# A change to a kernel

A Trainium2 kernel in raw Bass. Each change is traced through the code before it is run; then its result is given, and at the end why.

## The inputs

From the reference program:

~~~python
D_MODEL = 1024
BATCH = 1
SEQ = 512
DEPTH = 1
SSD_EXPAND = 2
D_INNER = SSD_EXPAND * D_MODEL
SSD_HEAD_DIM = 64
SSD_HEADS = D_INNER // SSD_HEAD_DIM
SSD_GROUPS = 8
SSD_STATE = 128
SSD_CONV = 5
SSD_CHUNK = 128
CONV_DIM = D_INNER + 2 * SSD_GROUPS * SSD_STATE
ATTN_HEAD_DIM = 64
ATTN_Q_HEADS = D_MODEL // ATTN_HEAD_DIM
ATTN_KV_HEADS = 4
ATTN_WIDTH = ATTN_Q_HEADS * ATTN_HEAD_DIM
KV_WIDTH = ATTN_KV_HEADS * ATTN_HEAD_DIM
WINDOW = 128
BLOCK = 128
N_BUCKETS = 32
MAX_DISTANCE = 128
D_FF = 4 * D_MODEL
EPS = 1e-6
IN_SPLITS = (D_INNER, CONV_DIM, 2 * SSD_HEADS, ATTN_WIDTH, KV_WIDTH, KV_WIDTH, 2 * D_MODEL)
N_IN = sum(IN_SPLITS)
DEPTH_2 = 2
N_A_LAYERS = DEPTH_2 // 2
N_B_LAYERS = DEPTH_2 - N_A_LAYERS
CHUNK = 128
A_WIDTH = 2 * D_MODEL
A_GROUPS = 8
A_GROUP_CH = A_WIDTH // A_GROUPS
HEAD_DIM = 64
N_Q_HEADS = D_MODEL // HEAD_DIM
N_KV_HEADS = 4
Q_PER_KV = N_Q_HEADS // N_KV_HEADS
B_WIDTH = N_Q_HEADS * HEAD_DIM
KV_WIDTH_2 = N_KV_HEADS * HEAD_DIM
def setup_inputs(seed=0):
    out = dict(first_inputs(seed))
    for name, value in second_inputs(seed + 1).items():
        if name != "x":
            out[name + "_2"] = value
    return out
def setup_inputs(seed=0):
    import zlib
    import numpy as np
    out = dict(_drawn_inputs(seed))
    spreads = {}
    factors = {'attn_sink': 8.0, 'a_ln_g_2': 3.626, 'a_ln_b_2': 8.0}
    for name, (base, spread) in spreads.items():
        noise = np.random.default_rng([zlib.crc32(name.encode()), seed]).standard_normal(out[name].shape)
        drawn = base * np.exp(spread * noise) if base else spread * noise
        out[name] = __import__('jax').numpy.asarray(drawn.astype(out[name].dtype))
    for name, factor in factors.items():
        out[name] = (out[name] * factor).astype(out[name].dtype)
    return out
~~~

## The kernel

This version passes the check below. Parts that the changes do not touch are left out, as marked.

~~~python
from contextlib import ExitStack
import math
import numpy as np
import concourse.bass as bass
from concourse import mybir
F32 = mybir.dt.float32
FR = mybir.dt.float32r
ALU = mybir.AluOpType
ACT = mybir.ActivationFunctionType
AX = mybir.AxisListType
P = 128
TOK = 512
NT = TOK // P
DM = 1024
KT = DM // P
NCOL = 512
DI = 2048
G = 8
R = 4
HP = 64
GW = R * HP
NH = G * R
NQ = 16
# ... lines 24 to 36 stand in the diff
                  ("conv_w", 160), ("conv_b", 32), ("d_skip", 32), ("a_log", 64), ("dt_bias", 64),
                  ("sink1", 16), ("sink2", 16), ("b_s", 8), ("b_gate", 16)):
    PC[_name] = _n
    _n += _w
# ... lines 41 to 45 left out
        self.eng, self.sem, self.n, self.i, self.n0, self.per = eng, sem, 0, None, 0, 0
# ... lines 47 to 62 left out
def two_blocks(nc, d, out):
    ctx = ExitStack()
    with ctx:
        map_start = (nc.sbuf_base + 31) // 32 * 32
        def at(name, offset, shape, dt=F32):
            return nc.alloc_sbuf_tensor_at(name, shape, dt, offset=map_start + offset)
        def sem(name):
            return ctx.enter_context(nc.semaphore(name))
        KB = 1024
        A0, B0, W0, RAW0, X0, R0, C0 = 0, 32 * KB, 96 * KB, 128 * KB, 144 * KB, 160 * KB, 198 * KB
        a_hi = at("a_hi", A0, [P, KT, TOK], FR)
        a_lo = at("a_lo", A0 + 16 * KB, [P, KT, TOK], FR)
# ... lines 75 to 87 left out
        small = at("small", c_at + 4 * KB + 512, [P, 80])
# ... lines 89 to 93 left out
        def col(name, i, n=1):
            return par[:, PC[name] + i:PC[name] + i + n]
# ... lines 96 to 171 left out
        y_hi = [[at(f"y_hi{j}_{k}", o + k * w, [P, TOK], FR) for k in range(4)]
                for j, (o, w) in enumerate(((B0 + 24 * KB, 2 * KB), (R0 + 16 * KB, 2 * KB), (B0 + 34 * KB, 8 * KB)))]
        y_lo = [[at(f"y_lo{j}_{k}", o + k * w, [P, TOK], FR) for k in range(4)]
                for j, (o, w) in enumerate(((B0 + 32 * KB, 8 * KB), (R0 + 24 * KB, 2 * KB), (B0 + 36 * KB, 8 * KB)))]
        g_even = at("g_even", B0 + 24 * KB, [P, 4, TOK])
        g_odd = at("g_odd", R0, [P, 4, TOK])
        gs = {n: [at(f"gs{n}_{part}", B0 + (8 * i + 4 * h) * KB, [P, 4, 2 * P], FR) for h, part in enumerate(("hi", "lo"))]
              for i, n in enumerate((1, 2, 4))}
        gu = at("gu", R0, [P, NT, NCOL])
        sz2 = at("sz2", R0 + 8 * KB, [P, NT, NCOL])
        ln_g = at("ln_g", R0 + 16 * KB, [P, DI])
        ln_b = at("ln_b", R0 + 24 * KB, [P, DI])
        wsT = at("wsT", R0 + 32 * KB, [P, G, P])
        junk2 = at("junk2", B0 + 24 * KB, [P, DI])
        ws_cur = at("ws_cur", R0 + 36 * KB, [P, 2, P])
        class Spare:
            def __init__(self, name, hi, lo):
                self.tiles_hi = [at(f"{name}_hi{k}", o, [P, NCOL], FR) for k, o in enumerate(hi)]
                self.tiles_lo = [at(f"{name}_lo{k}", o, [P, NCOL], FR) for k, o in enumerate(lo)]
            def hi(self, k):
                return self.tiles_hi[k][:, :]
            def lo(self, k):
# ... lines 194 to 199 left out
        mb = [ctx.enter_context(nc.psum_tensor(f"main{m}", [P, 512], F32)) for m in range(4)]
# ... lines 201 to 203 left out
        raw_landed = [sem(f"raw_landed{q}") for q in range(4)]
        hi_done = sem("hi_done")
        lo_done = sem("lo_done")
        step_done = sem("step_done")
        bank_full = sem("bank_full")
        bank_free = sem("bank_free")
        def one_up(count):
            return count + 1
        def load_quarter(eng, p, q, skipped=0):
            if isinstance(p, int):
                src = d["w_stream"][p - skipped, q]
            else:
                src = d["w_stream"][bass.ds(p - skipped, 1), q].rearrange("o p n -> p (o n)")
            eng.dma_start(raw[:, 2 * q:2 * q + 2, :].rearrange("p k n -> p (k n)"), src) \
               .then_inc(raw_landed[q], 16)
        def make_hi(eng, p, k, first=False):
# ... lines 220 to 224 left out
        def make_lo(eng, p, k):
            eng.wait_ge(hi_done, p * 8 + k + 1)
            eng.tensor_tensor(w_lo[:, k, :], raw[:, k, :], w_hi[:, k, :].bitcast(F32),
                              ALU.subtract).then_inc(lo_done, 1)
# ... lines 229 to 242 left out
        def main_step(eng, p, k, act_hi, act_lo, feature_major, og, first=True, last=True, free_wait=True,
                      before=None, after=None):
# ... lines 245 to 264 left out
        def part_step(eng, p, k, act_hi, act_lo, feature_major, og, part, first=True, last=True, spare=None):
# ... lines 266 to 287 left out
        def wait_full(eng, p, og, m):
            if m < 3:
                eng.wait_ge(bank_full, og * 3 + m + 1)
            else:
                eng.wait_ge(step_done, p * 8 + 8)
        slot_landed = [sem(f"slot_landed{m}") for m in range(NT)]
# ... lines 294 to 336 left out
            def at(self, i):
                return i % KT, slice(i // KT * 2 * P, i // KT * 2 * P + 2 * P)
# ... lines 339 to 363 left out
        class RowNorm:
# ... lines 365 to 392 left out
            def root(self, m):
                return small[:, self.s + m:self.s + m + 1]
# ... lines 395 to 404 left out
        minus_half = small[:, 0:1]
# ... lines 406 to 551 left out
        class Attention:
# ... lines 553 to 557 left out
            def span(self, c):
                lo = max(c - 1, 0)
                hi = min(c + (1 if self.w == 384 else 0), NT - 1)
                return lo, hi - lo + 1, (lo - (c - 1)) * P
            def act_take_kv(self, eng, p, og):
                for m in range(4):
                    wait_full(eng, p, og, m)
                    dst = kt_sb[:, m, :] if m < 2 else vt_sb[:, m - 2, :]
# ... lines 566 to 597 left out
            def dve_take_q(self, eng, j, ms):
                for m in ms:
                    for half in range(2):
                        rows, other = slice(half * HP, half * HP + HP), slice(HP - half * HP, 2 * HP - half * HP)
                        eng.wait_ge(q_hi, j * 8 + (self.b * 8 + 2 * m + half + 1))
                        lo = eng.scalar_tensor_tensor(self.q_hl[half][other, m, :], mb[m][rows, :], self.q_scale(j, half * 4 + m),
                                                      self.q_hl[half][rows, m, :].bitcast(F32), ALU.mult, ALU.subtract)
                    lo.then_inc(bank_free, 1)
            def pe_logits(self, eng, j, t, c, og):
# ... lines 607 to 624 left out
                lo, nb, off = self.span(c)
# ... lines 626 to 632 left out
            def pe_turn_p(self, eng, j, t, c):
                n = j * 32 + (self.b * 32 + t * 4 + c)
                lo, nb, off = self.span(c)
# ... lines 636 to 642 left out
            def pe_values(self, eng, j, t, c):
                half = t // 4
                n = j * 32 + (self.b * 32 + t * 4 + c)
                lo, nb, off = self.span(c)
# ... lines 647 to 658 left out
            def dve_logits(self, eng, j, t, cs=range(NT)):
                for c in cs:
                    n = j * 32 + (self.b * 32 + t * 4 + c)
                    lo, nb, off = self.span(c)
# ... lines 663 to 668 left out
                    bias, scale = (bias8[:, t], -1.0) if self.w == 384 else (dist, self.slope(j, t))
# ... lines 670 to 682 left out
            def act_exp(self, eng, j, t, cs):
# ... lines 684 to 689 left out
                for c in cs:
                    lo, nb, off = self.span(c)
# ... lines 692 to 715 left out
            def act_turned(self, eng, j, t, cs=range(NT)):
                for c in cs:
                    n = j * 32 + (self.b * 32 + t * 4 + c)
                    lo, nb, off = self.span(c)
# ... lines 720 to 782 left out
        norm2 = RowNorm(2, None, junk, 12)
# ... lines 784 to 910 left out
            def add(m):
                if m < 3:
                    res.dve_wait_gain(dve, m)
                res.dve_add_one(dve, m)
                res.wait_new(dve, m)
# ... lines 916 to 964 left out
        ln_landed, ws_landed, ws_masked = sem("ln_landed"), sem("ws_landed"), sem("ws_masked")
        v_mean, v_sq, v_ms, v_rs, v_norm = sem("v_mean"), sem("v_sq"), sem("v_ms"), sem("v_rs"), sem("v_norm")
        sp_full, sp_y = sem("sp_full"), sem("sp_y")
        yt_turned, yt_hi, yt_ready = sem("yt_turned"), sem("yt_hi"), sem("yt_ready")
# ... lines 969 to 971 left out
        def ao(k):
# ... lines 973 to 985 left out
        def x_landing(c):
            return 16 * (c + 2 + (c > 2))
        pair_sum = sem("pair_sum")
        pair_full = sem("pair_full")
        taken = [sem(f"taken{j}") for j in range(7)]
        g_sum, g_hi, g_ready = sem("g_sum"), sem("g_hi"), sem("g_ready")
        v_fn, uz_fn = sem("v_fn"), sem("uz_fn")
        f_sum, set_hi, set_ready = sem("f_sum"), sem("set_hi"), sem("set_ready")
        x_kept = sem("x_kept")
        FROM_A, FROM_C, FROM_B, FROM_D = 0, 4, 8, 12
        PAIR_SRC = (FROM_A, FROM_C, FROM_A, FROM_D, FROM_B, FROM_A, FROM_C)
        SUM3, SUM2, SUM4, SUM1 = 0, 2, 4, 6
# ... lines 998 to 1004 stand in the diff
            return raw_x[:, i:i + n, :] if i < 8 else raw[:, i - 8:i - 8 + n, :]
        def pair_hi(eng, c, t):
            base, j, kk = 8 * P_PAIR[c], t // 4, t % 4
            if kk % 2 == 0:
                if PAIR_SUM[j] is None:
                    if PAIR_SRC[j] < 8:
                        eng.wait_ge(slot_landed[PAIR_SRC[j] // 2 + kk // 2], x_landing(c))
                    else:
# ... lines 1013 to 1019 stand in the diff
            eng.wait_ge(hi_done, base + t + 1)
            eng.tensor_tensor(w_lo[:, t % 8, :], pair_tile(t // 4, t % 4)[:, 0, :], w_hi[:, t % 8, :].bitcast(F32),
                              ALU.subtract).then_inc(lo_done, 5 if t == 27 else 1)
        block = ctx.enter_context(nc.Block())
        @block.sync
        def _(sp):
            for m in range(NT):
                sp.wait_ge(slot_landed[m], 16)
            for q in range(4):
                load_quarter(sp, 0, q)
            for semaphore in (logits, biased, values, exp_done, den_done, p_in, att_out, f_ready, sp_y, yt_turned, yt_ready, z_gate, sp_full):
                sp.sem_inc(semaphore, 1)
            with sp.Fori(1, P_IN[2] + 1) as p:
                for q in range(4):
                    sp.wait_ge(lo_done, (p - 1) * 8 + 2 * q + 2)
                    load_quarter(sp, p, q)
            def load_pair(c, i):
                to = raw_x[:, 2 * i:2 * i + 2, :] if i < 4 else raw[:, 2 * i - 8:2 * i - 6, :]
                sp.dma_start(to.rearrange("p k n -> p (k n)"), d["w_pairs"][c, i]).then_inc(slot_landed[i] if i < 4 else side_landed[i % 2], 16)
            def load_x(m):
                sp.dma_start(x_res[:, m, :], x_dram[m]).then_inc(slot_landed[m], 16)
            sp.wait_ge(op1.turned, 2 * KT)
            sp.wait_ge(norm_sq, 2 * NT)
            for m in range(NT):
                res1.wait_new(sp, m)
                sp.dma_start(x_dram[m], x_res[:, m, :]).then_inc(x_kept, 16)
            sp.wait_ge(x_kept, 16 * NT)
# ... lines 1047 to 1059 stand in the diff
                def next_raw(q):
# ... lines 1061 to 1071 stand in the diff
                for i in range(2):
                    sp.wait_ge(lo_done, base + 22 + 2 * i)
                    x_slot(c, i)
                    next_raw(2 + i)
                for i in range(2, 4):
                    sp.wait_ge(lo_done, base + 22 + 2 * i)
                    x_slot(c, i)
                if c < 2:
# ... lines 1080 to 1085 stand in the diff
                            sp.wait_ge(lo_done, (p - 1) * 8 + 2 * q + 2)
                            load_quarter(sp, p, q, 12)
                    sp.wait_ge(op2.turned, 2 * KT)
                    sp.wait_ge(norm_sq, 3 * NT)
                    for m in range(NT):
                        res2.wait_new(sp, m)
                        sp.dma_start(x_dram[m], x_res[:, m, :]).then_inc(x_kept, 16)
                    sp.wait_ge(x_kept, 32 * NT)
                    for i in range(4):
                        load_pair(3, i)
# ... lines 1096 to 1102 stand in the diff
            sp.wait_ge(stored, 16 * NT)
        @block.gpsimd
        def _(pool):
            pool.memset(minus_half, -0.5).then_inc(half_set, 1)
# ... lines 1107 to 1161 left out
            for c in range(3):
# ... lines 1163 to 1165 left out
                for t in range(28):
                    pair_lo(pool, c, t)
            with pool.Fori(P_IN[7], P_V) as p:
                for k in range(KT):
                    make_lo(pool, p, k)
# ... lines 1171 to 1183 stand in the diff
            pool_turn(pool, res3, norm3, P_KV2, spare3)
            with pool.Fori(P_KV2 + 1, NPAN) as p:
                for k in range(KT):
                    make_lo(pool, p, k)
# ... lines 1188 to 1190 left out
        def _(act):
            ch = Chain(act, act_chain)
            def hi(p, ks=range(KT), first=False):
                for k in ks:
                    make_hi(act, p, k, first)
            def load(dst, src, signal):
                act.dma_start(dst, src).then_inc(signal, 16)
# ... lines 1198 to 1236 left out
            def centre(g, taken, pair):
                two = TILES[2 * pair:2 * pair + 2]
                act.wait_ge(bank_free, taken + (max(two) + 1))
                for m in two:
                    act.activation(u_acc[:, m, :], u_raw[:, m, :], ACT.Identity, bias=par[:, bass.ds(g * 4 + (PC["conv_b"] + m), 1)],
                                   scale=par[:, bass.ds(g * 20 + (PC["conv_w"] + m * 5 + 2), 1)]).then_inc(centred, 1)
# ... lines 1243 to 1302 left out
            def ssd_act(gp, half):
# ... lines 1304 to 1326 left out
                taken = gp * 12 + (4, 12)[half]
# ... lines 1328 to 1515 left out
            left, right = slice(0, 2 * P), slice(2 * P, 4 * P)
            def split_g(count, dst, src):
                act.wait_ge(g_sum, count)
                act.activation(dst, src, ACT.Copy).then_inc(g_hi, 1)
            def pair_his(c, t0, t1):
                for t in range(t0, t1):
                    pair_hi(act, c, t)
            def wait_product(c, j, q):
                if q == 0:
                    act.wait_ge(pair_full, 7 * c + j + 1)
                else:
                    act.wait_ge(step_done, 8 * P_PAIR[c] + 4 * j + 4)
            pair_his(3, 0, 1)
            split_g(4, gs[2][0][:, :, :], g_odd[:, :, right])
            split_g(5, gs[1][0][:, :, :], g_even[:, :, left])
            pair_his(3, 1, 3)
            split_g(6, gs[4][0][:, :, :], g_odd[:, :, left])
            pair_his(3, 3, 7)
            for m in range(NT):
                take_v(1, m)
            pair_his(3, 7, 8)
            act.wait_ge(step_done, 8 * (P_V + 1) + 8)
            split_g(3, a_hi[:, 0:4, right], g_even[:, :, right])
            def v_gelu(j, n, half):
                act.wait_ge(taken[j], 8)
                for q in range(2):
                    m = 2 * half + q
                    v = vv[:, m, n * NCOL:(n + 1) * NCOL]
                    act.activation(v, v, ACT.Gelu_apprx_tanh, scale=norm2.root(m),
                                   accum_out=small[:, 64 + n * 4 + m:65 + n * 4 + m]).then_inc(v_fn, 1)
# ... lines 1546 to 1561 stand in the diff
                               accum_out=small[:, 60 + m:61 + m]).then_inc(v_sq, 1)
# ... lines 1563 to 1572 stand in the diff
                for q in range(2):
                    m = 2 * half + q
                    act.activation(dst[:, m, :], dst[:, m, :], func, scale=norm2.root(m)).then_inc(uz_fn, 1)
# ... lines 1576 to 1628 stand in the diff
            for k in range(7):
                hi(P_A2O + 1, [k])
                for t in TURN_AT.get(k, ()):
                    y_round(3, t)
# ... lines 1633 to 1671 left out
        def _(pe):
            def panel(p, og, operand, feature_major, ready=None, first=True, last=True, free_wait=True, aux=None, k_off=0):
                for k in range(KT):
                    if ready is not None:
                        pe.wait_ge(*ready(k))
                    h, l = operand(k + k_off)
                    main_step(pe, p, k, h, l, feature_major, og, first, last, free_wait)
                    if aux is not None:
                        aux(k)
# ... lines 1681 to 1721 left out
            for k in range(KT):
                pe.wait_ge(op0.ready, k + 1)
                both, first = wdt[:, k, :, :].rearrange("p a h -> p (a h)"), wdt[:, k, 0, :]
# ... lines 1725 to 1800 left out
            for n in range(2):
                for kp in range(2):
                    def under(k, n=n, kp=kp):
# ... lines 1804 to 1807 left out
                    panel(P_SSD + 2 * n + kp, O_SSD + n, fo, True, ready=lambda k, kp=kp: (op_y.ready, 8 * kp + k + 1),
                          first=(kp == 0), last=(kp == 1), k_off=8 * kp, aux=under)
# ... lines 1810 to 1830 left out
            def heads(att, op, j, p, og):
                for t in range(KT):
                    def before(m):
# ... lines 1834 to 1852 left out
            for k in range(KT):
                if k == 0:
                    main_step(pe, P_GA, k, *ao(k), True, O_GA, before=before_ga, after=after_ga)
                else:
                    main_step(pe, P_GA, k, *ao(k), True, O_GA)
            pe.wait_ge(att_out, one_up(NQ))
            panel(P_GA + 1, O_GA + 1, ao, True, aux=lambda k: op_o1.pe(pe, [2 * k, 2 * k + 1]) if k < 4 else None)
            panel(P_AO, O_AO, bo, True, ready=lambda k: (op_o1.ready, k + 1))
# ... lines 1861 to 1867 stand in the diff
                    pe.wait_ge(lo_done, base + t + 1)
                    if kk == 0 and j >= 2:
                        pe.wait_ge(taken[j - 2], 2 * c + 2)
                    if kk == 0 and before is not None:
# ... lines 1872 to 1877 stand in the diff
                                           skip_group_check=not begin)
                        if q == 0 and kk == 3:
                            mm.then_inc(pair_full, 1)
                    mm.then_inc(step_done, 5 if t == 27 else 1)
                    if at_tile is not None:
                        at_tile(t)
            def set_tile(c, part, rows):
                def operand(kk, cols):
                    pe.wait_ge(set_ready, 16 * c + 4 * part - 4 + kk + 1)
# ... lines 1887 to 1890 left out
            def pair_chunk(c):
# ... lines 1892 to 1897 left out
                pair_product(c, 6, set_tile(c, 2, 1))
            def a_tile(k0, rows):
                return lambda kk, cols: tuple(x[:, k0 + kk, rows * 2 * P + cols.start:rows * 2 * P + cols.stop] for x in (a_hi, a_lo))
# ... lines 1901 to 1909 stand in the diff
                pair_product(c, 2, g_tile(2), None, at_tile)
                pair_product(c, 3, g_tile(4), None, at_tile)
                if c == 3:
                    pe.wait_ge(g_ready, 4)
                pair_product(c, 4, a_tile(0, 1), None, at_tile)
                pair_product(c, 5, g_tile(1), None, at_tile)
                pair_product(c, 6, a_tile(4, 1), None, at_tile)
            def fm(k):
                s_hi, s_lo = set1 if k < 4 else set2
                return s_hi[:, k % 4, :], s_lo[:, k % 4, :]
            head_panel(op1, res1, P_IN[0], O_MLP, ao, True, spare1, root_of=norm1)
# ... lines 1921 to 1926 left out
            pe.wait_ge(taken[5], 6)
            pe.wait_ge(taken[6], 6)
# ... lines 1929 to 1932 left out
            def gmlp_under(j):
                def aux(k):
                    if k == 0:
                        pe.wait_ge(v_norm, (2, 2, 4, 4)[j] * NT)
                        pe.wait_ge(ws_masked, j + 1)
                        pe.wait_ge(yt_ready, one_up(j * 4))
                        pe.wait_ge(sp_y, one_up(j * 4))
                    for c in MIX_AT.get(k, ()):
                        for g2 in range(2):
                            x = pe.matmul(ab[c][:, g2 * GW:(g2 + 1) * GW], ws_cur[:, g2, :], vv[:, c, j * NCOL + g2 * GW:j * NCOL + g2 * GW + GW],
                                          start=True, stop=True)
                        x.then_inc(sp_full, 1)
                    for t in TURN_AT.get(k, ()):
                        if t == 0:
                            pe.wait_ge(sp_y, one_up(j * 4 + 4))
                        if t >= 2:
                            pe.wait_ge(yt_ready, one_up(j * 4 + t - 1))
                        for c in range(NT):
# ... lines 1951 to 1965 stand in the diff
                under(k)
            panel(P_A2O + 1, O_A2O, yo, False, first=False, ready=lambda k: (yt_ready, one_up(8 + k + 1)), k_off=8)
            panel(P_A2O + 2, O_A2O + 1, yo, False, last=False)
# ... lines 1969 to 1998 left out
        def _(dve):
# ... lines 2000 to 2227 left out
            left, right = slice(0, 2 * P), slice(2 * P, 4 * P)
# ... lines 2229 to 2241 left out
            def w_sum3(c, h):
                dve.wait_ge(side_landed[h], 32 * (c + 1))
                b, dd = raw[:, 2 * h:2 * h + 2, :], raw[:, 4 + 2 * h:6 + 2 * h, :]
                dve.tensor_tensor(b, dd, b, ALU.subtract).then_inc(pair_sum, 1)
            def w_sum2(c, h):
                dve.wait_ge(pair_sum, 8 * c + SUM3 + h + 1)
                dve.wait_ge(lo_done, 8 * P_PAIR[c] + 2 * h + 2)
                a = raw_x[:, 2 * h:2 * h + 2, :]
                dve.tensor_tensor(a, a, raw[:, 2 * h:2 * h + 2, :], ALU.add).then_inc(pair_sum, 1)
# ... lines 2251 to 2341 left out
            dve.wait_ge(step_done, 8 * P_V)
            dve.wait_ge(op2.ready, 2 * KT)
            dve.tensor_tensor(g_even[:, :, :], a_hi[:, 0:4, :].bitcast(F32), a_lo[:, 0:4, :].bitcast(F32), ALU.add).then_inc(g_sum, 1)
            dve.tensor_tensor(g_odd[:, :, :], a_hi[:, 4:8, :].bitcast(F32), a_lo[:, 4:8, :].bitcast(F32), ALU.add).then_inc(g_sum, 1)
            dve.wait_ge(g_sum, 2)
            dve.tensor_tensor(g_even[:, :, right], g_even[:, :, left], g_even[:, :, right], ALU.subtract).then_inc(g_sum, 1)
            dve.wait_ge(g_sum, 3)
            dve.tensor_tensor(g_odd[:, :, right], g_odd[:, :, right], g_even[:, :, right], ALU.subtract).then_inc(g_sum, 1)
            dve.wait_ge(g_sum, 4)
            dve.tensor_tensor(g_even[:, :, left], g_odd[:, :, right], g_even[:, :, left], ALU.add).then_inc(g_sum, 1)
            dve.tensor_tensor(g_odd[:, :, left], g_odd[:, :, left], g_odd[:, :, right], ALU.subtract).then_inc(g_sum, 1)
# ... lines 2353 to 2365 stand in the diff
            take_product(3, 0, v_out(0, 2), False)
            w_sum1(3, 0)
            take_product(3, 1, v_out(0, 2), True)
            w_sum1(3, 1)
# ... lines 2370 to 2377 stand in the diff
                dve.wait_ge(bank_free, 4 * (O_V + 2))
                dve.wait_ge(v_fn, 6)
                dve.wait_ge(taken[6], 8)
                s4 = [small[:, 64 + 4 * n:68 + 4 * n] for n in range(4)]
                ch(dve.tensor_tensor(s4[0], s4[0], s4[1], ALU.add))
                ch(dve.tensor_tensor(s4[2], s4[2], s4[3], ALU.add))
                ch(dve.tensor_tensor(s4[0], s4[0], s4[2], ALU.add))
                dve.tensor_scalar(small[:, 16:20], s4[0], -1.0 / DI, None, ALU.mult).then_inc(v_mean, 1)
            def v_ready():
                dve.wait_ge(v_sq, NT)
                v = small[:, 60:64]
                dve.tensor_scalar(v, v, 1.0 / DI, EPS, ALU.mult, ALU.add).then_inc(v_ms, 1)
            def v_norm_cols(c0):
                c = slice(c0, c0 + 2 * NCOL)
                for m in range(NT):
                    part = vv[:, m, c]
                    ch.count(dve.scalar_tensor_tensor(part, part, small[:, 16 + m:17 + m], ln_g[:, c], ALU.add, ALU.mult))
                for m in range(NT):
                    ch.wait(NT - 1 - m)
                    part = vv[:, m, c]
                    dve.scalar_tensor_tensor(part, part, small[:, 60 + m:61 + m], ln_b[:, c], ALU.mult, ALU.add).then_inc(v_norm, 2)
            def mask_ws(j):
                if j:
                    dve.wait_ge(sp_full, one_up(j * 4))
                dve.tensor_tensor(ws_cur[:, :, :], wsT[:, 2 * j:2 * j + 2, :], mask_u.unsqueeze(1).broadcast_to((P, 2, P)), ALU.mult).then_inc(ws_masked, 1)
# ... lines 2403 to 2410 stand in the diff
                    ch.wait(0)
                    dve.tensor_tensor(sz2[:, c, :], sz2[:, c, :], gu[:, c, :], ALU.mult).then_inc(sp_y, 1)
            def y_rest(j, ks):
# ... lines 2414 to 2457 stand in the diff
            dve.wait_ge(step_done, 8 * P_KV2 + 8)
            dve.wait_ge(dist_landed, 16)
            for j in range(2):
                att2.dve_take_k(dve, j)
                att2.dve_query(dve, ch, j, op_o2 if j else None)
                def take_z(m):
                    wait_full(dve, j * 2 + (P_QZ + 1), j * 2 + (O_QZ + 1), m)
                    dve.tensor_copy(zt[:, m, :], mb[m][:, :]).then_inc(bank_free, 1)
# ... lines 2466 to 2501 left out
def weight_stream(w):
    win = w["w_in"][0]
    panels = []
    def add(m, rows=0):
        m = m[rows:rows + DM]
        panels.append(m.reshape(4, 2, P, NCOL).transpose(0, 2, 1, 3).reshape(4, P, 2 * NCOL))
# ... lines 2508 to 2510 left out
    def col(m, i, n=NCOL):
        return m[:, i:i + n]
# ... lines 2513 to 2533 left out
    for i in range(8):
        add(col(w["w_mlp_in"][0], i * NCOL))
    for n in range(2):
        add(col(w["w_mlp_out"][0], n * NCOL), 3 * DM)
# ... lines 2538 to 2543 stand in the diff
    add(np.concatenate([w["w_k_2"], w["w_v_2"]], axis=1))
    b_in = w["b_w_in_2"][0]
    for j in range(2):
        add(q_cols(b_in[:, 0:1024], j))
        add(col(b_in, 1024 + j * NCOL))
    for n in range(2):
        add(col(w["b_w_out_2"][0], n * NCOL))
    assert len(panels) == NSTREAM
    return np.stack(panels)
# ... lines 2553 to 2559 stand in the diff
              for n in (0, NCOL) for r in (0, NCOL)]
    return np.concatenate(blocks)
def packed_params(w):
# ... lines 2563 to 2599 left out
~~~

## The check

Each version is built for the chip and then run in the instruction-level simulator with its race detector on. The run must end, and the outputs must be finite and agree with the reference within bounds. A version can fail by a data race, a semaphore race, a deadlock, NaN or inf, wrong values, a read of memory that it has not written, or a refusal by the build. The simulator fills memory that was never written with NaN and refuses most reads of bytes that still belong to an earlier tile.

## Change 1, to the kernel above

~~~diff
--- before.py
+++ after.py
@@ -24,13 +24,13 @@
 EPS = 1e-6
 NEG = -1.0e30
 P_X0, P_Z, P_KV, P_SSD, P_QG, P_GA, P_AO, P_WO = 0, 2, 12, 13, 17, 21, 23, 25
-P_MLP, P_V, P_UZ, P_A2O, P_KV2, P_QZ, P_BO, NPAN = 27, 49, 55, 71, 75, 76, 80, 82
+P_MLP, P_V, P_UZ, P_A2O, P_KV2, P_QZ, P_BO, NPAN = 27, 49, 55, 69, 73, 74, 78, 80
 P_IN = (27, 28, 29, 34, 35, 40, 41, 46)
-P_PAIR = (30, 36, 42, 51, 55, 59, 63, 67)
+P_PAIR = (30, 36, 42, 51, 57, 61, 65)
 P_OUT = 47
-NSTREAM = 50
+NSTREAM = 52
 O_X0, O_Z, O_KV, O_SSD, O_QG, O_GA, O_AO, O_WO = 0, 2, 12, 13, 15, 19, 21, 23
-O_MLP, O_V, O_A2O, O_KV2, O_QZ, O_BO = 25, 35, 37, 39, 40, 44
+O_MLP, O_V, O_UZ, O_A2O, O_KV2, O_QZ, O_BO = 25, 35, 37, 39, 41, 42, 46
 PC = {}
 _n = 0
 for _name, _w in (("pre_mix", 8), ("pre_mlp", 8), ("a_pre", 8), ("kv_norm", 8), ("b_pre", 8), ("ssd_norm", 16),
@@ -998,7 +998,7 @@
         PAIR_SUM = (None, None, SUM2, None, SUM3, SUM1, SUM4)
         NEAR, FAR, LOW, HIGH = (ab[0], ab[1]), (ab[2], ab[3]), (mb[0], mb[1]), (mb[2], mb[3])
         def bank_pair(c, j):
-            x, z = (NEAR, FAR) if c < 4 else ((LOW, HIGH) if c % 2 == 0 else (HIGH, LOW))
+            x, z = (NEAR, FAR) if c < 4 else ((HIGH, LOW) if c % 2 == 0 else (LOW, HIGH))
             return x if j % 2 == 0 else z
         def pair_tile(j, kk, n=1):
             i = PAIR_SRC[j] + kk
@@ -1013,7 +1013,7 @@
                         eng.wait_ge(side_landed[kk // 2], 32 * (c + 1))
                 else:
                     eng.wait_ge(pair_sum, 8 * c + PAIR_SUM[j] + kk // 2 + 1)
-            eng.wait_ge(step_done, base + t - (15 if c > 3 and 4 <= t < 8 else 7))
+            eng.wait_ge(step_done, base + t - (15 if c > 4 and 4 <= t < 8 else 7))
             eng.activation(w_hi[:, t % 8, :], pair_tile(j, kk)[:, 0, :], ACT.Copy).then_inc(hi_done, 5 if t == 27 else 1)
         def pair_lo(eng, c, t):
             base = 8 * P_PAIR[c]
@@ -1047,13 +1047,13 @@
             for i in range(4):
                 load_pair(0, i)
             def x_slot(c, i):
-                if c in (2, 7):
+                if c in (2, 6):
                     load_x(i)
                 else:
                     load_pair(c + 1, i)
-            for c in range(8):
+            for c in range(7):
                 base = 8 * P_PAIR[c]
-                if c < 4:
+                if c < 5:
                     for q in range(4):
                         sp.wait_ge(lo_done, base - 8 + 2 * q + 2)
                         load_pair(c, 4 + q)
@@ -1061,11 +1061,14 @@
                     if c < 3:
                         sp.sem_inc(raw_landed[q], 64)
                         load_quarter(sp, P_IN[2 * c + 3], q, 4 * c + 4)
-                    elif c < 7:
+                    elif c == 3:
+                        sp.sem_inc(raw_landed[q], 64)
+                        load_quarter(sp, P_UZ, q, 16)
+                    elif c < 6:
                         load_pair(c + 1, 4 + q)
                     else:
-                        sp.sem_inc(raw_landed[q], 320)
-                        load_quarter(sp, P_A2O, q, 32)
+                        sp.sem_inc(raw_landed[q], 192)
+                        load_quarter(sp, P_A2O, q, 28)
                 for q in range(2):
                     sp.wait_ge(lo_done, base + 18 + 2 * q)
                     next_raw(q)
@@ -1080,6 +1083,10 @@
                     for q in range(4):
                         sp.wait_ge(lo_done, P_IN[2 * c + 3] * 8 + 2 * q + 2)
                         load_quarter(sp, P_IN[2 * c + 3] + 1, q, 4 * c + 4)
+                if c == 3:
+                    for q in range(4):
+                        sp.wait_ge(lo_done, P_UZ * 8 + 2 * q + 2)
+                        load_quarter(sp, P_UZ + 1, q, 16)
                 if c == 2:
                     with sp.Fori(P_OUT, P_V + 2) as p:
                         for q in range(4):
@@ -1096,7 +1103,7 @@
             with sp.Fori(P_A2O + 1, NPAN) as p:
                 for q in range(4):
                     sp.wait_ge(lo_done, (p - 1) * 8 + 2 * q + 2)
-                    load_quarter(sp, p, q, 32)
+                    load_quarter(sp, p, q, 28)
             for m in range(NT):
                 res4.wait_new(sp, m)
                 sp.dma_start(out[0, m * P:(m + 1) * P, :], x_res[:, m, :]).then_inc(stored, 16)
@@ -1171,13 +1178,19 @@
             pool_turn_late(pool, res2, norm2, P_V, spare2)
             for k in range(KT):
                 make_lo(pool, P_V + 1, k)
-            for c in range(3, 8):
+            for t in range(28):
+                pair_lo(pool, 3, t)
+            for k in range(KT):
+                make_lo(pool, P_UZ, k)
+            for k in range(KT):
+                make_lo(pool, P_UZ + 1, k)
+                if k == 1:
+                    pool.wait_ge(v_ms, 1)
+                    v = small[:, 60:64]
+                    pool.tensor_tensor(v, v, minus_half.broadcast_to((P, NT)), ALU.pow).then_inc(v_rs, 1)
+            for c in range(4, 7):
                 for t in range(28):
                     pair_lo(pool, c, t)
-                    if c == 4 and t == 21:
-                        pool.wait_ge(v_ms, 1)
-                        v = small[:, 60:64]
-                        pool.tensor_tensor(v, v, minus_half.broadcast_to((P, NT)), ALU.pow).then_inc(v_rs, 1)
             with pool.Fori(P_A2O, P_KV2) as p:
                 for k in range(KT):
                     make_lo(pool, p, k)
@@ -1546,16 +1559,16 @@
             pair_his(3, 8, 18)
             v_gelu(1, 2, 0)
             pair_his(3, 18, 28)
-            pair_his(4, 0, 2)
+            hi(P_UZ, [0, 1])
             v_gelu(5, 3, 0)
             v_gelu(5, 3, 1)
-            pair_his(4, 2, 3)
+            hi(P_UZ, [2])
             for q in range(2):
                 wait_product(3, 6, q)
                 m = 2 + q
                 act.activation(vv[:, m, 2 * NCOL:3 * NCOL], bank_pair(3, 6)[q][:, :], ACT.Gelu_apprx_tanh, scale=norm2.root(m),
                                accum_out=small[:, 72 + m:73 + m]).then_inc(taken[6], 1)
-            pair_his(4, 3, 8)
+            hi(P_UZ, range(3, KT))
             def square_v(m):
                 act.wait_ge(*((v_sq, m) if m else (v_mean, 1)))
                 act.activation(junk2[:, :], vv[:, m, :], ACT.Square, bias=small[:, 16 + m:17 + m],
@@ -1563,10 +1576,10 @@
             def copy_product(c, j, dst, half):
                 for q in range(2):
                     wait_product(c, j, q)
-                    if j == 0 and c > 4:
-                        act.wait_ge(sp_y, one_up(4 * (c - 4) - 3 + q))
-                    elif j == 2 and c > 4:
-                        act.wait_ge(yt_turned, one_up(4 * (c - 4)))
+                    if j == 0:
+                        act.wait_ge(sp_y, one_up(4 * (c - 4) + 1 + q))
+                    elif j == 2:
+                        act.wait_ge(yt_turned, one_up(4 * (c - 3)))
                     act.activation(dst[:, 2 * half + q, :], bank_pair(c, j)[q][:, :], ACT.Copy).then_inc(taken[j], 1)
             def uz_act(c, j, dst, half, func):
                 act.wait_ge(taken[j], 2 * c + 2)
@@ -1576,53 +1589,56 @@
             def y_round(j, t):
                 act.wait_ge(yt_turned, one_up(j * 4 + t + 1))
                 act.activation(y_dst(j, t, 0), ab[t % 2][:, :], ACT.Copy).then_inc(yt_hi, 1)
-            for c in range(4, 8):
-                j = c - 4
+            def take_uz(n, dst, func):
+                for m in range(NT):
+                    wait_full(act, P_UZ + n, O_UZ + n, m)
+                    act.activation(dst[:, m, :], mb[m][:, :], func, scale=norm2.root(m)).then_inc(bank_free, 1)
+            hi(P_UZ + 1, [0])
+            for m in range(NT):
+                square_v(m)
+                hi(P_UZ + 1, [m + 1])
+            hi(P_UZ + 1, [5, 6])
+            take_uz(0, gu, ACT.Gelu_apprx_tanh)
+            act.activation(small[:, 2:3], minus_half, ACT.Silu)
+            hi(P_UZ + 1, [7])
+            pair_his(4, 0, 7)
+            take_uz(1, sz2, ACT.Silu)
+            act.activation(small[:, 1:2], minus_half, ACT.Gelu_apprx_tanh)
+            pair_his(4, 7, 8)
+            for c in range(4, 7):
+                j = c - 3
                 pair_his(c, 8, 13)
-                if j == 0:
-                    square_v(0)
-                    copy_product(c, 0, gu, 0)
-                    pair_his(c, 13, 15)
-                    square_v(1)
-                    pair_his(c, 15, 17)
-                    square_v(2)
-                    pair_his(c, 17, 18)
-                    copy_product(c, 2, sz2, 0)
-                    square_v(3)
-                    pair_his(c, 18, 20)
-                    uz_act(c, 1, gu, 0, ACT.Gelu_apprx_tanh)
-                else:
-                    copy_product(c, 0, gu, 0)
-                    pair_his(c, 13, 15)
-                    y_round(j - 1, 0)
-                    pair_his(c, 15, 16)
-                    uz_act(c, 1, gu, 0, ACT.Gelu_apprx_tanh)
-                    pair_his(c, 16, 17)
-                    y_round(j - 1, 1)
-                    pair_his(c, 17, 18)
-                    y_round(j - 1, 2)
-                    y_round(j - 1, 3)
-                    copy_product(c, 2, sz2, 0)
-                    pair_his(c, 18, 20)
+                copy_product(c, 0, gu, 0)
+                pair_his(c, 13, 15)
+                y_round(j - 1, 0)
+                pair_his(c, 15, 16)
+                uz_act(c, 1, gu, 0, ACT.Gelu_apprx_tanh)
+                pair_his(c, 16, 17)
+                y_round(j - 1, 1)
+                pair_his(c, 17, 18)
+                y_round(j - 1, 2)
+                y_round(j - 1, 3)
+                copy_product(c, 2, sz2, 0)
+                pair_his(c, 18, 20)
                 act.activation(small[:, 2:3], minus_half, ACT.Silu)
                 pair_his(c, 20, 25)
                 copy_product(c, 4, sz2, 1)
                 pair_his(c, 25, 28)
-                if c < 7:
+                if c < 6:
                     pair_his(c + 1, 0, 2)
                 else:
                     hi(P_A2O, [0, 1])
                 uz_act(c, 5, sz2, 1, ACT.Silu)
                 uz_act(c, 5, sz2, 0, ACT.Silu)
                 act.activation(small[:, 1:2], minus_half, ACT.Gelu_apprx_tanh)
-                if c < 7:
+                if c < 6:
                     pair_his(c + 1, 2, 3)
                 else:
                     hi(P_A2O, [2])
                 for q in range(2):
                     wait_product(c, 6, q)
                     act.activation(gu[:, 2 + q, :], bank_pair(c, 6)[q][:, :], ACT.Gelu_apprx_tanh, scale=norm2.root(2 + q)).then_inc(taken[6], 1)
-                if c < 7:
+                if c < 6:
                     pair_his(c + 1, 3, 8)
                 else:
                     hi(P_A2O, range(3, KT))
@@ -1861,7 +1877,7 @@
             panel(P_AO + 1, O_AO + 1, bo, True)
             panel(P_WO, O_WO, ao, False, ready=lambda k: (mix_ready, k + 1))
             tail_panel(P_WO + 1, O_WO + 1, ao, turn=(op1, res1))
-            def pair_product(c, j, operand, before=None, at_tile=None):
+            def pair_product(c, j, operand, before=None, at_tile=None, before_next=None):
                 base, banks, begin = 8 * P_PAIR[c], bank_pair(c, j), j in (0, 1, 3, 5)
                 for kk in range(4):
                     t = 4 * j + kk
@@ -1872,6 +1888,8 @@
                         pe.wait_ge(*before)
                     wh, wl = w_hi[:, t % 8, :], w_lo[:, t % 8, :]
                     for q in range(2):
+                        if kk == 0 and q == 1 and before_next is not None:
+                            pe.wait_ge(*before_next)
                         hq, lq = operand(kk, slice(q * P, q * P + P))
                         for n, (lhs, rhs) in enumerate(((hq, wh), (hq, wl), (lq, wh))):
                             mm = pe.matmul(banks[q][:, :], lhs, rhs, start=(begin and kk == 0 and n == 0), stop=(kk == 3 and n == 2),
@@ -1901,9 +1919,10 @@
             def g_tile(n):
                 return lambda kk, cols: (gs[n][0][:, kk, cols], gs[n][1][:, kk, cols])
             def gmlp_pair(c, at_tile=None):
-                first = {3: (taken[6], 6), 4: (bank_free, 4 * (O_V + 2))}.get(c, (taken[5], 2 * c))
-                second = {3: (taken[5], 6), 4: (bank_free, 4 * (O_V + 2))}.get(c, (taken[6], 2 * c))
-                pair_product(c, 0, a_tile(0, 0), first, at_tile)
+                first = {3: (taken[6], 6), 4: (bank_free, 4 * (O_UZ + 2) - 1)}.get(c, (taken[5], 2 * c))
+                first_next = {4: (bank_free, 4 * (O_UZ + 2))}.get(c)
+                second = {3: (taken[5], 6), 4: (bank_free, 4 * (O_UZ + 2))}.get(c, (taken[6], 2 * c))
+                pair_product(c, 0, a_tile(0, 0), first, at_tile, first_next)
                 pair_product(c, 1, a_tile(4, 0), second, at_tile)
                 if c == 3:
                     pe.wait_ge(g_ready, 3)
@@ -1951,15 +1970,16 @@
                             x = pe.transpose(ab[t % 2][:, c * P:c * P + P], sz2[:, c, t * P:t * P + P], ident)
                         x.then_inc(yt_turned, 1)
                 return aux
-            gmlp_pair(4)
-            for c in range(5, 8):
-                under = gmlp_under(c - 5)
+            panel(P_UZ, O_UZ, ao, False)
+            panel(P_UZ + 1, O_UZ + 1, ao, False)
+            for c in range(4, 7):
+                under = gmlp_under(c - 4)
                 gmlp_pair(c, lambda t, under=under: under(t // 2) if t % 2 == 0 and t < 14 else None)
             def after_pair(m):
                 if m == 0:
-                    pe.wait_ge(taken[5], 16)
+                    pe.wait_ge(taken[5], 14)
                 elif m == 2:
-                    pe.wait_ge(taken[6], 16)
+                    pe.wait_ge(taken[6], 14)
             under = gmlp_under(3)
             for k in range(KT):
                 main_step(pe, P_A2O, k, *yo(k), False, O_A2O, True, False, before=after_pair if k == 0 else None)
@@ -2353,13 +2373,12 @@
             def split_lo(count, dst, src, of):
                 dve.wait_ge(g_hi, count)
                 dve.tensor_tensor(dst, src, of.bitcast(F32), ALU.subtract).then_inc(g_ready, 1)
-            w_sum3(3, 0)
-            w_sum3(3, 1)
             split_lo(1, gs[2][1][:, :, :], g_odd[:, :, right], gs[2][0][:, :, :])
             split_lo(2, gs[1][1][:, :, :], g_even[:, :, left], gs[1][0][:, :, :])
-            w_sum2(3, 0)
             split_lo(3, gs[4][1][:, :, :], g_odd[:, :, left], gs[4][0][:, :, :])
-            w_sum2(3, 1)
+            for h in range(2):
+                w_sum3(3, h)
+                w_sum2(3, h)
             w_sum4(3, 0)
             w_sum4(3, 1)
             split_lo(4, a_lo[:, 0:4, right], g_even[:, :, right], a_hi[:, 0:4, right])
@@ -2370,8 +2389,6 @@
             take_product(3, 2, v_out(0, 3), False)
             take_product(3, 3, v_out(0, 3), True)
             take_product(3, 4, v_out(1, 3), False)
-            w_sum3(4, 0)
-            w_sum3(4, 1)
             take_product(3, 5, v_out(0, 3), True, "early")
             take_product(3, 5, v_out(1, 3), True)
             def v_stats():
@@ -2403,8 +2420,11 @@
             def spatial(j, cs):
                 for c in cs:
                     dve.wait_ge(sp_full, one_up(j * 4 + c + 1))
-                    dve.wait_ge(uz_fn, 6 * j + 6)
-                    dve.wait_ge(taken[6], 2 * (j + 4) + 2)
+                    if j:
+                        dve.wait_ge(uz_fn, 6 * j)
+                        dve.wait_ge(taken[6], 2 * (j + 3) + 2)
+                    else:
+                        dve.wait_ge(bank_free, 4 * (O_UZ + 2))
                     for g2 in range(2):
                         u = gu[:, c, g2 * GW:(g2 + 1) * GW]
                         ch.count(dve.scalar_tensor_tensor(u, ab[c][:, g2 * GW:(g2 + 1) * GW], col("b_s", j * 2 + g2), u, ALU.add, ALU.mult))
@@ -2414,44 +2434,40 @@
                 for k in ks:
                     dve.wait_ge(yt_hi, j * 4 + k + 1)
                     dve.tensor_tensor(y_dst(j, k, 1), ab[k % 2][:, :], y_dst(j, k, 0).bitcast(F32), ALU.subtract).then_inc(yt_ready, 1)
+            v_stats()
             dve.wait_ge(ws_landed, 16)
-            for c in range(4, 8):
-                j = c - 4
+            mask_ws(0)
+            v_ready()
+            dve.wait_ge(ln_landed, 32)
+            dve.wait_ge(v_rs, 1)
+            v_norm_cols(0)
+            v_norm_cols(2 * NCOL)
+            w_sum3(4, 0)
+            w_sum3(4, 1)
+            for c in range(4, 7):
+                j = c - 3
                 w_sum2(c, 0)
-                if j == 0:
-                    v_stats()
-                else:
-                    spatial(j - 1, (0, 1))
+                spatial(j - 1, (0, 1))
                 w_sum2(c, 1)
-                if j:
-                    spatial(j - 1, (2, 3))
+                spatial(j - 1, (2, 3))
                 take_product(c, 1, t_out(gu, 0), True)
                 w_sum4(c, 0)
                 w_sum4(c, 1)
-                if j:
-                    y_rest(j - 1, (0, 1))
+                y_rest(j - 1, (0, 1))
                 w_sum1(c, 0)
                 w_sum1(c, 1)
-                if j:
-                    y_rest(j - 1, (2, 3))
+                y_rest(j - 1, (2, 3))
                 take_product(c, 3, t_out(sz2, 0), True)
                 mask_ws(j)
-                if j == 0:
-                    v_ready()
-                    dve.wait_ge(ln_landed, 32)
-                    dve.wait_ge(v_rs, 1)
-                    v_norm_cols(0)
-                elif j == 1:
-                    v_norm_cols(2 * NCOL)
                 take_product(c, 5, t_out(sz2, 0), True, "early")
                 take_product(c, 5, t_out(sz2, 1), True)
-                if c < 7:
+                if c < 6:
                     w_sum3(c + 1, 0)
                     w_sum3(c + 1, 1)
             spatial(3, range(NT))
             y_rest(3, range(4))
             for m in range(NT):
-                dve.wait_ge(slot_landed[m], x_landing(7) + 16)
+                dve.wait_ge(slot_landed[m], x_landing(6) + 16)
             res3.dve_take(dve, 0)
             res3.dve_gain(dve, ch, 0)
             dve_turn(dve, ch, res3, norm3, op3, O_A2O + 1, P_A2O + 3)
@@ -2538,6 +2554,8 @@
     a_in = w["a_w_in_2"][0]
     for n in range(2):
         add(col(a_in, 2048 + n * NCOL))
+    add(col(a_in, 0))
+    add(col(a_in, 4096))
     for n in range(2):
         for kp in range(2):
             add(col(w["a_w_out_2"][0], n * NCOL), kp * DM)
@@ -2553,7 +2571,7 @@
 def weight_pairs(w):
     out, a_in = w["w_mlp_out"][0], w["a_w_in_2"][0]
     pairs = [out[c * DM:(c + 1) * DM] for c in range(3)] + [a_in[:, 3072:4096]]
-    pairs += [np.concatenate([a_in[:, j * NCOL:(j + 1) * NCOL], a_in[:, 4096 + j * NCOL:4096 + (j + 1) * NCOL]], axis=1) for j in range(4)]
+    pairs += [np.concatenate([a_in[:, j * NCOL:(j + 1) * NCOL], a_in[:, 4096 + j * NCOL:4096 + (j + 1) * NCOL]], axis=1) for j in range(1, 4)]
     return np.stack([pair_stream(m) for m in pairs])
 def pair_stream(m):
     blocks = [m[r:r + NCOL, n:n + NCOL].reshape(2, 2, P, NCOL).transpose(0, 2, 1, 3).reshape(2, P, 2 * NCOL)
~~~

### Trace

**Step 1. The hunks, in order.**
- Constants: `P_UZ` 55 now names two ordinary panels (55, 56). `P_PAIR` drops one entry. `P_A2O` 69, `P_KV2` 73, `P_QZ` 74, `P_BO` 78, `NPAN` 80, `NSTREAM` 52, new `O_UZ` 37, `O_A2O` 39.
- `bank_pair`: HIGH and LOW swap for c ≥ 4.
- `pair_hi`: the looser 15-step wait applies only for c > 4.
- SP: seven pairs; panels `P_UZ` and `P_UZ + 1` are loaded; skip offsets 16 and 28; `raw_landed` increments of 64 and 192.
- Pool: pair 3, then `make_lo` for the two panels with the `pow`, then pairs 4 to 6.
- ACT: `hi(P_UZ...)`, `take_uz` into `gu` and `sz2`, `square_v` moved, the pair loop shortened.
- PE: `before_next`, new bank waits, two `panel(P_UZ..., ao, False)` calls, `after_pair` thresholds 14.
- DVE: reordered sums for pair 3, LayerNorm moved before the loop, new `spatial` waits, `x_landing(6)`.
- Host: two panels added to the stream; pairs for j = 1 to 3.

**Step 2. Stream indices.** V panels 49 and 50 use skip 12, giving 37 and 38. `load_quarter(sp, P_UZ, q, 16)` gives 39, then 40. `P_A2O` with 28 gives 41, and panel 79 gives 51, the last of 52. The host adds its two panels (columns 0 and 4096) directly after the V columns. The indices agree.

**Step 3. Do the `raw_landed` counts keep up?** Pair 3 covers panels 51 to 54, which is 64 units, supplied by `sem_inc(raw_landed[q], 64)`. Panels 57 to 68 are twelve, supplied by 192. The counts match.

**Step 4. Slot landings.** Per slot: first x load 1, pair 0 2, pairs 1 and 2 give 4, `load_x` at c = 2 gives 5, pair 3 6, pairs 4, 5, 6 give 9, `load_x` at c = 6 gives 10. `x_landing(6) + 16` is 16·9 + 16 = 160. For c = 4, `load_pair(4, 4 + q)` waits `lo_done` on panel 56; pairs 5 and 6 come from `next_raw`. Each pair is loaded once.

**Step 5. `w_hi` slot reuse.** Pair 4 has base 456. Its tile 4 reuses the slot of panel 56's k = 4, whose `step_done` is 448 + 5 = 453 = base + 4 − 7. That is exactly the tighter wait. For c = 5, tile 4 follows tile 20 of pair 4, finished at base − 11, which is base + 4 − 15. Both hold.

**Step 6. Bank handover.** V ends at `bank_free` 148. `take_uz` adds 8, reaching 156 = 4·39. Pair 4's product 0 uses HIGH. Its q = 0 targets `mb[2]` and waits for 155, so panel 56's m = 2 has been taken. q = 1 targets `mb[3]` and waits for 156 through `before_next`. Product 1 uses LOW and waits for 156. At c = 6 the odd products are in LOW, so `taken[5]` 14 gates m = 0 and `taken[6]` 14 gates m = 2. No conflict here.

**Step 7. Could the moved LayerNorm deadlock?** Pool stops after k = 1 of panel 56 for `v_ms`. That needs `v_sq` 4 from ACT, whose `square_v(0)` needs `v_mean`. DVE's `v_stats` waits `taken[6]` 8, raised by ACT before `hi(P_UZ, range(3, KT))`. ACT's interleaved `hi(P_UZ + 1, [m + 1])` needs steps of panel 55, whose low parts Pool has already made. The chain is acyclic. `w_sum3(4, ...)` afterwards needs raw data loaded once panel 56's low parts exist, and Pool resumes after `v_rs`.

**Step 8. The mixing under pair 4.** `under(0)` writes `ab`, last used by pair 3. It waits `v_norm` 8, issued by DVE after its pair 3 takes; ACT's takes precede `bank_free` 156, on which pair 4 already waited. `ws_masked` 1 is supplied by `mask_ws(0)`. `spatial(0, ...)` waits `bank_free` 156, after both `take_uz` calls. `copy_product(4, 0, gu, 0)` waits `sp_y` one_up(1 + q), and the `sz2` copy waits for four transposes. For j = 1, `taken[6]` 10 and `uz_fn` 6 match the counts through c = 4.

**Step 9. What operand do the new panels read?** `panel(P_UZ, O_UZ, ao, False)` runs after pair 3. The body of `ao` is left out; its uses, as the operand of the model-width input panels next to `a_tile`'s explicit `a_hi, a_lo`, indicate `a_hi[:, k, :]` and `a_lo[:, k, :]`. Do these still hold the normalised input?

DVE first forms `g_even` from `a_hi[:, 0:4, :]` plus `a_lo`. It then executes `g_even[:, :, right] = g_even[:, :, left] - g_even[:, :, right]`. Call the blocks A11 (k 0–3, tokens 0–255), A21 (k 0–3, tokens 256–511), A12 and A22 (k 4–7). The right half now holds A11 − A21.

ACT then runs `act.wait_ge(step_done, 8 * (P_V + 1) + 8)` and `split_g(3, a_hi[:, 0:4, right], g_even[:, :, right])`. DVE completes it with `split_lo(4, a_lo[:, 0:4, right], ...)`. A21 is therefore overwritten in place by A11 − A21 once panel 50 is finished.

That suits the seven-product scheme: `pair_product(c, 4, a_tile(0, 1), ...)` wants exactly this difference, and c = 3 waits `g_ready` 4 for it. The other sums agree: `g_odd` right is A21 + A22 − A11, and `g_even` left is A21 + A22.

**Step 10. Is A21 put back before panel 55?** Pairs 4 to 6 still use `a_tile(0, 1)` as the difference, so it must be there when they read it. No hunk writes `a_hi` or `a_lo` between pair 3 and the panels. `panel(P_UZ...)` passes no `ready` or replacement operand.

For m = 0 and 1 the panels read A11 and A12 and are right. For m = 2 and 3 they compute (A11 − A21)·W1 + A22·W2 in place of A21·W1 + A22·W2. A middle trip, k = 2, m = 2, reads columns 256–383 of `a_hi[:, 2, :]`, inside `right`. At k = 5 the operand is intact.

**Step 11. Race or only bad data?** PE waited `g_ready` 4 within pair 3, after both replacement writes. The read is ordered and the bytes are written and finite, so neither the race detector nor the NaN fill objects.

**Step 12. Does the error survive?** `take_uz` applies gelu and silu to the wrong products in `gu[:, 2:4, :]` and `sz2[:, 2:4, :]`. `spatial(0, ...)` multiplies them with the mixed values; the transposed result feeds the first 512 rows of the `a_w_out_2` product for tokens 256–511. A quarter of that branch's width is wrong over half the sequence, at full magnitude. Nothing downstream cancels it.

**Step 13. Forecast.** Counters, banks and queues close in steps 2 to 8. The certain fault is the new panels' read of the overwritten A21 block, met on every schedule. The remaining doubt is the unseen body of `ao`. The run should end with finite but wrong outputs.

Verdict before the run: it gives wrong values (chance of passing: 4 in 100).

### Result

The version failed with a data race.

~~~text
RaceCondition: Single-core race (core 0)
READ(raw_53) without proper synchronization with prior op WRITE(raw_53) which is DVE instruction #1111, but this READ is only synchronized with DVE instructions through #1110.
Prior Instruction I-17494 : DVE TensorTensor wait:S[side_landed1]>=128 out=[dt.float32@raw_53_set+1024:[[4096, 128], [1, 1024]]] in=[dt.float32@raw_53_set+3072:[[4096, 128], [1, 1024]], dt.float32@raw_53_set+1024:[[4096, 128], [1, 1024]]] op=AluOpType.subtract  update:S[pair_sum]++1
Current Instruction I-17497 : DVE TensorTensor wait:S[lo_done]>=412 out=[dt.float32@raw_x_163_set+1024:[[4096, 128], [1, 1024]]] in=[dt.float32@raw_x_163_set+1024:[[4096, 128], [1, 1024]], dt.float32@raw_53_set+1024:[[4096, 128], [1, 1024]]] op=AluOpType.add  update:S[pair_sum]++1
Prior Instruction Traceback:
  File
~~~

## Trying a fix

The message: DVE's `w_sum2(3, 1)`, waiting `lo_done` 412, reads the `raw` half that `w_sum3(3, 1)` writes. Its `pair_sum` wait is 8*3 + 0 + 1 + 1 = 26. The change's `for h` loop raises `pair_sum` to 25 by `w_sum3(3, 0)`, 26 by `w_sum2(3, 0)` and only 27 by `w_sum3(3, 1)`, so 26 no longer covers that write. `SUM3`, `SUM2` = 0, 2 require both `w_sum3` first; pair 4 keeps that order. The traceback is cut. Restoring the order mends producer and all counted waits. Step 9's overwritten A21 is a second, hidden fault: the difference needs another place until panel 56 has read A21. The `sz2` bytes appear idle until `take_uz(1, ...)`; pair 3 can read it there, and ACT can move it before `sz2` is filled.

~~~diff
--- before.py
+++ after.py
@@ -178,4 +178,5 @@
         gs = {n: [at(f"gs{n}_{part}", B0 + (8 * i + 4 * h) * KB, [P, 4, 2 * P], FR) for h, part in enumerate(("hi", "lo"))]
               for i, n in enumerate((1, 2, 4))}
+        gs[3] = [at(f"gs3_{part}", R0 + (8 + 4 * h) * KB, [P, 4, 2 * P], FR) for h, part in enumerate(("hi", "lo"))]
         gu = at("gu", R0, [P, NT, NCOL])
         sz2 = at("sz2", R0 + 8 * KB, [P, NT, NCOL])
@@ -1549,5 +1550,5 @@
             pair_his(3, 7, 8)
             act.wait_ge(step_done, 8 * (P_V + 1) + 8)
-            split_g(3, a_hi[:, 0:4, right], g_even[:, :, right])
+            split_g(3, gs[3][0][:, :, :], g_even[:, :, right])
             def v_gelu(j, n, half):
                 act.wait_ge(taken[j], 8)
@@ -1603,4 +1604,9 @@
             hi(P_UZ + 1, [7])
             pair_his(4, 0, 7)
+            act.wait_ge(g_ready, 4)
+            act.wait_ge(step_done, 8 * (P_UZ + 1) + 4)
+            act.activation(a_hi[:, 0:4, right], gs[3][0][:, :, :].bitcast(F32), ACT.Copy).then_inc(g_hi, 1)
+            act.activation(a_lo[:, 0:4, right], gs[3][1][:, :, :].bitcast(F32), ACT.Copy).then_inc(g_hi, 1)
+            act.wait_ge(g_hi, 6)
             take_uz(1, sz2, ACT.Silu)
             act.activation(small[:, 1:2], minus_half, ACT.Gelu_apprx_tanh)
@@ -1931,5 +1937,5 @@
                 if c == 3:
                     pe.wait_ge(g_ready, 4)
-                pair_product(c, 4, a_tile(0, 1), None, at_tile)
+                pair_product(c, 4, g_tile(3) if c == 3 else a_tile(0, 1), None, at_tile)
                 pair_product(c, 5, g_tile(1), None, at_tile)
                 pair_product(c, 6, a_tile(4, 1), None, at_tile)
@@ -2379,8 +2385,9 @@
             for h in range(2):
                 w_sum3(3, h)
+            for h in range(2):
                 w_sum2(3, h)
             w_sum4(3, 0)
             w_sum4(3, 1)
-            split_lo(4, a_lo[:, 0:4, right], g_even[:, :, right], a_hi[:, 0:4, right])
+            split_lo(4, gs[3][1][:, :, :], g_even[:, :, right], gs[3][0][:, :, :])
             take_product(3, 0, v_out(0, 2), False)
             w_sum1(3, 0)
~~~

With both `w_sum3` first, count 26 means both writes are done. Panels 55 and 56 now read an intact A21; the copies wait for panel 56's k = 3 at `step_done` 452, precede the `sz2` writes by `g_hi` 6, and reach pair 4 through `bank_free` 156. The new risk is a left-out user of the bytes at `R0 + 8 * KB` during pair 3, or a left-out count that still assumes eight pairs. A pass is likelier than not. Chance of passing: 70 in 100.

The patched version passed the check.

The run bears out the patch as a whole: the reported race is gone and the outputs agree; it was not run on a chip. It cures the race. The A21 hunks were not tested alone; that the `sz2` bytes are idle during pair 3 was a guess at left-out lines. The A21 hunks add two ACT copies, which `take_uz(1, ...)` now waits for; `act.wait_ge(g_ready, 4)` repeats order that pair 3 and `step_done` already give.

## Why change 1 failed

Where a counted wait relies on the increment of the instruction that wrote the bytes, it protects a read only while the count that it names cannot be reached before that increment. The message shows the gap: the write is DVE instruction #1111, and the read is synchronized only through #1110. Before the change both `w_sum3` calls stood ahead of both `w_sum2` calls, which gave each count its meaning.

The Trainium skill, in its VectorE page on perf modes, agrees that the drain does not make a same-engine read-after-write safe. Harm on a chip is unclear: its measured cases are a one-column scalar and a tail read at once, while here 1024 columns are read in the order in which they were written.

The second fault, which no run showed, has its own rule: an operand may be replaced in place only after the last reader of its old value, unless that value is put back before the next such reader, and the change added two readers of A21.

The trace in hindsight. No step visited the `pair_sum` counts. Step 1 recorded "reordered sums for pair 3" and no later step returned to it. Step 13 then claimed "Counters, banks and queues close in steps 2 to 8", although those steps never counted `pair_sum`. The new loop, set beside `SUM3, SUM2, SUM4, SUM1 = 0, 2, 4, 6`, shows it. Step 13's forecast that the run would end with finite but wrong outputs was false: the race detector stopped it.

The counts recomputed from steps 2 to 6 hold. The finding of steps 9 to 12, that panels 55 and 56 read A21 after it was replaced, is likely a real second fault hidden behind the race; it rests on the left-out body of `ao`. Its wrong values were never run alone, since the patched version mends both at once.

To carry over. When a change reorders instructions that increment one shared semaphore, list the new increments in issue order and check, for each wait on a fixed count, that this count still cannot be reached before the increment of the producer whose bytes are read, on the same engine too.
